# A change to a kernel

A Trainium2 kernel in Tile. Each change is traced through the code before it is run; then its result is given, and at the end why.

## The inputs

From the reference program:

~~~python
D_MODEL = 1024
BATCH = 1
SEQ = 512
DEPTH = 2
GRID_W = 64
CTX_LEN = 256
N_MIXERS = 3
N_HEADS = 16
N_KV_HEADS = 4
HEAD_DIM = 64
Q_PER_KV = N_HEADS // N_KV_HEADS
WINDOW = 128
ATTN_BLOCK = 128
ATTN_SCALE = HEAD_DIM ** -0.5
ROPE_BASE = 10000.0
ROPE_FREQS = HEAD_DIM // 4
CHUNK = 128
GMLP_WIDTH = D_MODEL
GMLP_GROUPS = 8
GMLP_GROUP_DIM = GMLP_WIDTH // GMLP_GROUPS
CONV_WIDTH = 3
N_EXPERTS = 16
N_EXPERT_GROUPS = 4
EXPERTS_PER_GROUP = N_EXPERTS // N_EXPERT_GROUPS
TOP_K = 2
D_EXPERT = 512
MOE_BLOCK = 128
ALPHA = (2 * DEPTH) ** 0.25
BETA = (8 * DEPTH) ** -0.25
LN_EPS = 1e-5
kernel_name = "hybrid_dit_interleaved_moe"
_drawn_inputs = setup_inputs
def setup_inputs(seed: int = 0) -> dict:
    key = jax.random.key(seed)
    keys = jax.random.split(key, 32)
    kgen = (keys[i] for i in range(32))
    D = D_MODEL
    def nrm(shape, scale):
        return jax.random.normal(next(kgen), shape, jnp.float32) * scale
    n_a = len(range(0, DEPTH, N_MIXERS))
    n_b = len(range(1, DEPTH, N_MIXERS))
    n_c = len(range(2, DEPTH, N_MIXERS))
    qkv_width = (N_HEADS + 2 * N_KV_HEADS) * HEAD_DIM
    return {
        "x": nrm((BATCH, SEQ, D), 1.0),
        "c": nrm((BATCH, D), 1.0),
        "ctx": nrm((BATCH, CTX_LEN, D), 1.0),
        "c_ctx": nrm((D,), 1.0),
        "w_mod": nrm((DEPTH, D, 6 * D), 0.5 * D ** -0.5),
        "b_mod": nrm((DEPTH, 6 * D), 0.02),
        "ln1_g": 1.0 + nrm((DEPTH, D), 0.02),
        "ln1_b": nrm((DEPTH, D), 0.02),
        "ln2_g": 1.0 + nrm((DEPTH, D), 0.02),
        "ln2_b": nrm((DEPTH, D), 0.02),
        "router_w": nrm((D, N_EXPERTS), D ** -0.5),
        "router_bias": nrm((N_EXPERTS,), 0.01),
        "moe_w1": nrm((DEPTH, N_EXPERTS, D, D_EXPERT), D ** -0.5),
        "moe_w3": nrm((DEPTH, N_EXPERTS, D, D_EXPERT), D ** -0.5),
        "moe_w2": nrm((DEPTH, N_EXPERTS, D_EXPERT, D), BETA * D_EXPERT ** -0.5),
        "a_w_qkv": nrm((n_a, D, qkv_width), D ** -0.5),
        "a_w_o": nrm((n_a, N_HEADS * HEAD_DIM, D), BETA * (N_HEADS * HEAD_DIM) ** -0.5),
        "a_sink": nrm((n_a, N_HEADS), 0.5),
        "b_w_in": nrm((n_b, D, 2 * GMLP_WIDTH), D ** -0.5),
        "b_b_in": nrm((n_b, 2 * GMLP_WIDTH), 0.02),
        "b_ln_g": 1.0 + nrm((n_b, GMLP_WIDTH), 0.02),
        "b_ln_b": nrm((n_b, GMLP_WIDTH), 0.02),
        "b_w_s": nrm((n_b, GMLP_GROUPS, CHUNK, CHUNK), 0.5 * CHUNK ** -0.5),
        "b_b_s": 1.0 + nrm((n_b, CHUNK, GMLP_GROUPS), 0.02),
        "b_w_out": nrm((n_b, GMLP_WIDTH, D), BETA * GMLP_WIDTH ** -0.5),
        "c_w_in": nrm((n_c, D, 3 * D), D ** -0.5),
        "c_w_conv": nrm((n_c, CONV_WIDTH, D), CONV_WIDTH ** -0.5),
        "c_w_out": nrm((n_c, D, D), BETA * D ** -0.5),
    }
def setup_inputs(seed=0):
    import zlib
    import numpy as np
    out = dict(_drawn_inputs(seed))
    spreads = {}
    factors = {'ctx': 5.907,
     'b_mod': 3.123,
     'a_sink': 64.0,
     'b_b_in': 8.0,
     'b_ln_g': 64.0,
     'b_ln_b': 64.0,
     'b_b_s': 38.935,
     'router_bias': 2.708}
    for name, (base, spread) in spreads.items():
        noise = np.random.default_rng([zlib.crc32(name.encode()), seed]).standard_normal(out[name].shape)
        drawn = base * np.exp(spread * noise) if base else spread * noise
        out[name] = jnp.asarray(drawn.astype(out[name].dtype))
    for name, factor in factors.items():
        out[name] = (out[name] * factor).astype(out[name].dtype)
    return out
~~~

## The kernel

This version passes the check below. Parts that the changes do not touch are left out, as marked.

~~~python
import math
from contextlib import ExitStack
import concourse.bass as bass
import concourse.tile as tile
from concourse import mybir
from concourse._compat import with_exitstack
F32 = mybir.dt.float32
F32R = mybir.dt.float32r
BF = mybir.dt.bfloat16
I32 = mybir.dt.int32
AF = mybir.ActivationFunctionType
OP = mybir.AluOpType
AX = mybir.AxisListType
ALPHA = 4.0 ** 0.25
EPS = 1e-5
D = 1024
T = 512
NT = 4
# ... lines 19 to 24 stand in the diff
def make_consts():
    import numpy as np
    a = np.zeros((128, C_END), np.float32)
    i = np.arange(128)
    a[:, C_ID:C_ID + 128] = np.eye(128)
    a[:, C_MP:C_MP + 128] = np.where(i[None, :] < i[:, None], NEG, 0.0)
# ... lines 31 to 48 left out
    a[:, C_MISC] = i
    a[:, C_MISC + 1:C_MISC + 5] = j[None, :]
    return a
@with_exitstack
def hybrid_kernel(ctx: ExitStack, tc: tile.TileContext, A, out, dbg=None, stop=None):
    nc = tc.nc
# ... lines 55 to 61 stand in the diff
    dr = ctx.enter_context(tc.tile_pool(name="dr", bufs=1, space=bass.MemoryType.DRAM))
    pass
    uid = [0]
    def nid():
        uid[0] += 1
        return uid[0]
    def slot(shape, dt=F32, nm="s"):
        return S.tile(shape, dt, name=f"{nm}{nid()}", tag="s")
    def xslot(shape, dt=F32, nm="x"):
        return XP.tile(shape, dt, name=f"{nm}{nid()}", tag="x")
    def psA():
        return ps.tile([128, 1024], F32, name=f"pa{nid()}", tag="A", bufs=2)
    def psB():
        return ps.tile([128, 512], F32, name=f"pb{nid()}", tag="B", bufs=2)
    def psT(dt=F32):
        return ps.tile([128, 512], dt, name=f"pt{nid()}", tag="T", bufs=2)
# ... lines 78 to 84 stand in the diff
    pieces += [("xT", j) for j in range(4)]
    pieces += [("qkv", j) for j in range(4, 12)]
    pieces += [("mod", 0, j) for j in range(16, 48)]
    pieces += [("mod", 1, j) for j in range(48)]
    pieces += [("wo", j) for j in range(8)]
# ... lines 90 to 100 left out
    pos = {p: i for i, p in enumerate(pieces)}
# ... lines 102 to 104 left out
    LS, LR = [4], [8]
    limit = [pos["moe", 0, E - 1, 11] + 1]
    def issue(n):
        while issued[0] < min(n, limit[0]):
            p = pieces[issued[0]]
            src = A[p[0]]
            for q in p[1:]:
                src = src[q]
            t = slot([128, 1024], F32, "raw")
            SP.dma_start(t, src)
            raws[p] = t
            issued[0] += 1
    def split(src):
        hi = slot([128, 1024], F32R, "wh")
        lo = slot([128, 1024], F32R, "wl")
        SC.copy(hi, src)
        V.tensor_sub(lo, src, hi.bitcast(F32))
        return hi, lo
# ... lines 123 to 133 left out
    def raw(*p):
        i = pos[p]
        used.add(i)
        issue(i + 1)
        return raws[p]
    def hl(*p):
        ensure_split(pos[p] + 1)
        return pairs[p]
    def adv(*p):
        i = pos[p]
        issue(i + 1 + LR[0])
        ensure_split(i + 1 + LS[0])
        issue(i + 1 + LS[0] + LR[0])
    cc = cst.tile([128, C_END], F32, name="cc")
# ... lines 148 to 154 stand in the diff
    rb = cst.tile([128, 16], F32, name="rb")
    SC.dma_start(rb, A["rbias"].to_broadcast([128, 16]))
    rw = cst.tile([128, 8, 16], F32, name="rw")
# ... lines 158 to 163 stand in the diff
    SC.activation(cs[:, :, 16:32], cvec[:, 8:16, None].to_broadcast([128, 8, 16]), AF.Silu)
    sel2 = cst.tile([128, 2], F32R, name="sel2")
    V.tensor_copy(sel2[:, 0:1], cc[:, C_SEL:C_SEL + 1])
    V.tensor_copy(sel2[:, 1:2], cc[:, C_SELX:C_SELX + 1])
    idr = cst.tile([128, 128], F32R, name="idr")
    V.tensor_copy(idr, idf)
# ... lines 170 to 173 left out
    iotab = cst.tile([128, 128], BF, name="iotab")
    V.tensor_copy(iotab, cc[:, C_IOTA:C_IOTA + 128])
    trib = cst.tile([128, 128], BF, name="trib")
    V.tensor_copy(trib, cc[:, C_TRI:C_TRI + 128])
    onesb = cst.tile([128, 128], BF, name="onesb")
    V.memset(onesb, 1.0)
    selr = cst.tile([128, 128], F32R, name="selr")
    V.tensor_copy(selr, cc[:, C_SEL:C_SEL + 128])
    nsink = cst.tile([128, 16], F32, name="nsink")
# ... lines 183 to 190 stand in the diff
        if j % 4 == 0:
            gacc[l] = psB()
        p = gacc[l]
        c0 = (j // 2 % 2) * 256
        for k in range(4):
            PE.matmul(p[32 * k:32 * k + 32, c0:c0 + 256], cs[:, (j % 2) * 4 + k, :], w[:, k * 256:(k + 1) * 256],
                      start=(j % 2 == 0), stop=(j % 2 == 1), skip_group_check=True)
        adv("mod", l, j)
        if j % 4 < 3:
            return
        n = j // 4
        ph = tt2([128, 512], F32R, "gph")
# ... lines 203 to 221 stand in the diff
            SC.dma_start(bm, A["bmod"][l:l + 1, n * 512:(n + 1) * 512])
            r = tt2([1, 512], F32, "gr")
            V.tensor_add(r, q[0:1, :], bm)
            row = l * 4 + (n - 4) // 2
            SC.dma_start(mdr[row:row + 1, (n % 2) * 512:(n % 2) * 512 + 512], r)
    def load_row(ap, nm="row", alloc=slot):
        t = alloc([128, D], F32, nm)
        SC.dma_start(t, ap.to_broadcast([128, D]))
        return t
# ... lines 231 to 248 stand in the diff
        hl("qkv", j)
    for a in range(4):
# ... lines 251 to 257 stand in the diff
        r = slice(i * 128, (i + 1) * 128)
        for j in range(4):
            wh, wl = hl(w, 4 * c + j)
            for kk in range(2):
                k = 2 * j + kk
                hh, hlo = h[k]
                o = slice(kk * 512, kk * 512 + 512)
                PE.matmul(p, hh[:, r], wh[:, o], start=(k == 0), stop=False)
                PE.matmul(p, hh[:, r], wl[:, o], start=False, stop=False)
                PE.matmul(p, hlo[:, r], wh[:, o], start=False, stop=(k == 7))
    def rope(p, t, nh):
        n = nh * 64
        t1 = tt2([128, 512], F32, "rp1")[:, :n]
        t2 = tt2([128, 512], F32, "rp2")[:, :n]
# ... lines 272 to 276 left out
        tv = t2.rearrange("p (h a b i) -> p h a b i", a=2, b=2, i=16)
# ... lines 278 to 305 left out
        V.tensor_tensor(kl, kv_, kh.bitcast(F32), op=OP.subtract)
# ... lines 307 to 319 left out
    LS[0], LR[0] = 4, 5
# ... lines 321 to 324 left out
        for _ in range(n):
# ... lines 326 to 356 left out
    OT = {}
    LR[0] = 6
    def att_unit(t, p, prev):
        lo, hi = max(t - 1, 0), min(t + 2, 4)
# ... lines 361 to 365 left out
        nm = small([128, 8], F32, "nm")
        sums = small([128, 8], F32, "sums")
        pv = att_pv(*prev) if prev else iter(())
        for j in range(8):
# ... lines 370 to 387 left out
            if j % 4 == 3:
                js = slice(j - 3, j + 1)
                es = small([128, 4], F32, "es")
# ... lines 391 to 396 left out
        for _ in pv:
            pass
        return P, list(range(lo, hi)) + [4, 5]
    def att_pv(t, p, P, kbs):
# ... lines 401 to 403 left out
        for i, kb in enumerate(kbs):
            tl = slot([128, 2, 512], F32, "PT")
            for a in range(2):
                pt = psT()
# ... lines 408 to 422 left out
        OT[t, p] = slot([128, 2, 512], F32R, "OT")
# ... lines 424 to 428 left out
            cur = att_unit(t, p, prev)
            prev = (t, p) + cur
            gem(8)
    for _ in att_pv(*prev):
        pass
# ... lines 434 to 440 stand in the diff
        mv = small([128, 2], F32, "mv")
# ... lines 442 to 506 stand in the diff
        si = ss[:, :, :, None].to_broadcast([128, 4, 4, 4])
        V.tensor_tensor(gt, sj, si, op=OP.is_gt)
        V.tensor_tensor(eq, sj, si, op=OP.is_equal)
        V.tensor_tensor(eq, eq, pair[:, None, :, :].to_broadcast([128, 4, 4, 4]), op=OP.mult)
        V.tensor_add(gt, gt, eq)
# ... lines 512 to 520 stand in the diff
        ge = small([128, 4, 4], F32, "rge")
        gj = gs[:, None, :].to_broadcast([128, 4, 4])
        gi = gs[:, :, None].to_broadcast([128, 4, 4])
        V.tensor_tensor(gg, gj, gi, op=OP.is_gt)
        V.tensor_tensor(ge, gj, gi, op=OP.is_equal)
        V.tensor_mul(ge, ge, pair)
        V.tensor_add(gg, gg, ge)
        rg = small([128, 4], F32, "rrg")
# ... lines 529 to 591 stand in the diff
        GP.indirect_dma_start(out=xg, out_offset=None, in_=hdr,
                              in_offset=bass.IndirectOffsetOnAxis(ap=gi, axis=0),
                              bounds_check=T - 1, oob_is_err=False)
        return xg
    def to_xT(xg):
        xt = [slot([128, 8, 128], F32R, "xt") for _ in range(2)]
        for a in range(2):
            pt = psT()
            for k in range(4):
                c = (a * 4 + k) * 128
                PE.transpose(pt[:, k * 128:(k + 1) * 128], xg[:, c:c + 128], idf)
            d = slice(a * 4, a * 4 + 4)
            pv = pt.rearrange("p (k n) -> p k n", k=4)
            SC.copy(xt[0][:, d, :], pv)
            V.tensor_sub(xt[1][:, d, :], pv, xt[0][:, d, :].bitcast(F32))
        return xt
    def gemm1(xt, get, adv):
        p = psA()
        for k in range(8):
            w = get(k)
            for a, b in ((0, 0), (0, 1), (1, 0)):
                for n in range(2):
                    ns = slice(n * 512, n * 512 + 512)
                    PE.matmul(p[:, ns], xt[a][:, k, :], w[b][:, ns], start=(k == 0 and a + b == 0),
                              stop=(k == 7 and a == 1))
            adv(k)
        return p
    def glu(p):
        s = tt2([128, 512], F32, "si")
        SC.activation(s, p[:, :512], AF.Silu)
        V.tensor_mul(s, s, p[:, 512:])
        return s
    def to_hT(s):
        pt = psT()
        for k in range(4):
            PE.transpose(pt[:, k * 128:(k + 1) * 128], s[:, k * 128:(k + 1) * 128], idf)
        hh = tt2([128, 512], F32R, "hh")
        hlo = tt2([128, 512], F32R, "hl")
# ... lines 630 to 637 stand in the diff
            for a, b in ((0, 0), (0, 1), (1, 0)):
                for n in range(2):
# ... lines 640 to 669 stand in the diff
            p = gemm1(xt, lambda j: hl("moe", l, e, j), lambda j: adv("moe", l, e, j))
            s = glu(p)
            if e + 1 < E:
                xt = to_xT(xg)
# ... lines 674 to 679 left out
    def overflow_plan(l):
        R = RT[l]
# ... lines 682 to 686 left out
        V.tensor_scalar(ov, pp, 128.5, None, op0=OP.is_gt)
# ... lines 688 to 694 left out
        V.tensor_reduce(cum, q, axis=AX.X, op=OP.add)
# ... lines 696 to 704 left out
        V.tensor_reduce(jb[:, 0:7], L, axis=AX.X, op=OP.add)
        V.tensor_sub(jb[:, 0:7], iota7, jb[:, 0:7])
        V.tensor_scalar(jb[:, 0:7], jb[:, 0:7], 1.0, -128.0, op0=OP.add, op1=OP.mult)
        ints = small([128, 8], I32, "oint", 1)
        V.tensor_copy(ints[:, 0:7], eb[:, 0:7])
        V.tensor_copy(ints[:, 7:8], cum[:, 15:16])
# ... lines 711 to 738 stand in the diff
            V.tensor_tensor(q, R["key"], e1[:, None, :].to_broadcast([128, 4, 16]), op=OP.mult)
            kb = small([128, 4], F32, "okb", 1)
            V.tensor_reduce(kb, q, axis=AX.X, op=OP.add)
            V.tensor_scalar(kb, kb, R["jb"][:, b:b + 1], None, op0=OP.add)
            ab = small([128, 4, 8], BF, "oab", 1)
            for t in range(4):
                q8 = tt2([128, 8, 16], F32, "oq8")
                V.tensor_tensor(q8, R["aux"][:, t].rearrange("p e c -> p c e"),
                                e1[:, None, :].to_broadcast([128, 8, 16]), op=OP.mult)
# ... lines 748 to 750 left out
            p = psB()
            for t in range(4):
                oh = small([128, 128], BF, "oh", 6)
                V.tensor_scalar(oh, iotab, kb[:, t:t + 1], None, op0=OP.is_equal)
                PE.matmul(p[:, 0:8], oh, ab[:, t, :], start=(t == 0), stop=(t == 3))
# ... lines 756 to 886 stand in the diff
    r = {}
    c = np.ascontiguousarray
    r["x"] = c(g["x"][0].reshape(4, 128, D))
    r["xT"] = c(g["x"][0].T.reshape(4, 2, 128, T).transpose(0, 2, 1, 3).reshape(4, 128, 1024))
    r["cT"] = c(g["ctx"][0].T.reshape(2, 4, 128, 256).transpose(0, 2, 1, 3).reshape(2, 128, 1024))
    r["cvec"] = c(np.concatenate([g["c"][0].reshape(8, 128).T, g["c_ctx"].reshape(8, 128).T], 1))
# ... lines 893 to 899 stand in the diff
    r["rbias"] = c(g["router_bias"].reshape(1, 16))
    r["sink"] = c(g["a_sink"].reshape(1, 16))
    w = g["a_w_qkv"][0].reshape(4, 2, 128, 3, 512)[:, :, :, [2, 0, 1]]
    r["qkv"] = c(w.transpose(3, 0, 2, 1, 4).reshape(12, 128, 1024))
    w = g["a_w_o"][0].reshape(2, 2, 4, 64, 1024).transpose(0, 2, 1, 3, 4).reshape(4, 2, 128, 2, 512)
    r["wo"] = c(w.transpose(3, 0, 2, 1, 4).reshape(8, 128, 1024))
    moe = np.empty((2, E, 12, 128, 1024), np.float32)
# ... lines 907 to 922 left out
def kernel(**inputs):
# ... lines 924 to 927 left out
    A = {k: nc.dram_tensor("in_" + k, a.shape, mybir.dt.from_np(a.dtype), kind="ExternalInput").ap()
# ... lines 929 to 934 left out
~~~

## The check

Each version is built for the chip and then run in the instruction-level simulator with its race detector on. The run must end, and the outputs must be finite and agree with the reference within bounds. A version can fail by a data race, a semaphore race, a deadlock, NaN or inf, wrong values, a read of memory that it has not written, or a refusal by the build. The simulator fills memory that was never written with NaN and refuses most reads of bytes that still belong to an earlier tile. Tile gives a tile its slot at its first write; tiles of one tag take their slots in the order in which the code first writes them, while other ready work may be reordered; a deadlock over slots is found when the kernel is built.

## Change 1, to the kernel above

~~~diff
--- before.py
+++ after.py
@@ -19,6 +19,7 @@
 E = 16
 NEG = -1.0e30
 OOB = 16384.0
+NS = 36
 C_ID, C_MP, C_MN, C_COS, C_SIN, C_IOTA, C_TRI, C_SEL, C_SELX, C_T16, C_PAIR, C_MISC = (
     0, 128, 256, 384, 640, 896, 1024, 1152, 1280, 1408, 1664, 1680)
 C_END = 1712
@@ -55,7 +56,7 @@
     dbg = dbg or {}
     V, SC, PE, GP, SP = nc.vector, nc.scalar, nc.tensor, nc.gpsimd, nc.sync
     cst = ctx.enter_context(tc.tile_pool(name="cst", bufs=1))
-    S = ctx.enter_context(tc.tile_pool(name="s", bufs=36))
+    S = ctx.enter_context(tc.tile_pool(name="s", bufs=NS))
     XP = ctx.enter_context(tc.tile_pool(name="xp", bufs=6))
     sm = ctx.enter_context(tc.tile_pool(name="sm", bufs=1))
     ps = ctx.enter_context(tc.tile_pool(name="ps", bufs=2, space=bass.MemoryType.PSUM))
@@ -78,7 +79,7 @@
     def small(shape, dt=F32, nm="m", bufs=2):
         return sm.tile(shape, dt, name=f"{nm}_{nid()}", tag=nm, bufs=bufs)
     def tt2(shape, dt=F32, nm="t"):
-        return sm.tile(shape, dt, name=f"{nm}_{nid()}", tag="t2", bufs=10)
+        return sm.tile(shape, dt, name=f"{nm}_{nid()}", tag="t2", bufs=9)
     dump = lambda name, ap: SP.dma_start(dbg[name], ap) if name in dbg else None
     pieces = [("mod", 0, j) for j in range(16)]
     pieces += [("cT", 0), ("cT", 1)] + [("qkv", j) for j in range(4)]
@@ -148,7 +149,7 @@
     SC.dma_start(cc, A["consts"])
     cvec = cst.tile([128, 16], F32, name="cvec")
     SC.dma_start(cvec, A["cvec"])
-    bcol = cst.tile([128, 2, 16], F32, name="bcol")
+    bcol = cst.tile([128, 2, 32], F32, name="bcol")
     SC.dma_start(bcol, A["bcol"])
     sinkv = cst.tile([128, 16], F32, name="sinkv")
     SC.dma_start(sinkv, A["sink"].to_broadcast([128, 16]))
@@ -158,6 +159,10 @@
     SC.dma_start(rw, A["rw"])
     binu = cst.tile([128, 8], F32, name="binu")
     SC.dma_start(binu, A["binu"])
+    lncol = cst.tile([128, 2, 4, 8], F32, name="lncol")
+    SC.dma_start(lncol, A["lncol"])
+    onesf = cst.tile([128, 128], F32, name="onesf")
+    GP.memset(onesf, 1.0)
     idf = cc[:, C_ID:C_ID + 128]
     cs = cst.tile([128, 8, 32], F32, name="cs")
     SC.activation(cs[:, :, 0:16], cvec[:, 0:8, None].to_broadcast([128, 8, 16]), AF.Silu)
@@ -183,8 +188,8 @@
     V.tensor_scalar(nsink, sinkv, -1.0, None, op0=OP.mult)
     mdr = dr.tile([8, D], F32, name="mdr")
     hdr = dr.tile([T, D], F32, name="hdr")
-    ydr = dr.tile([2 * T, D], F32, name="ydr")
-    mcol = [cst.tile([128, 16, 2], F32, name=f"mcol{l}") for l in range(2)]
+    zdr = [dr.tile([T, D], F32, name=f"zdr{l}") for l in range(2)]
+    mcol = [cst.tile([128, 32, 2], F32, name=f"mcol{l}") for l in range(2)]
     gacc = {}
     def gemv(l, j):
         w = raw("mod", l, j)
@@ -203,19 +208,21 @@
         pl = tt2([128, 512], F32R, "gpl")
         SC.copy(ph, p)
         V.tensor_sub(pl, p, ph.bitcast(F32))
-        q = psT()
-        if n < 4:
+        if n in (0, 1, 2, 3, 6, 7, 8, 9):
+            q = psT()
             for c in range(4):
                 PE.matmul(q[:, 2 * c:2 * c + 2], ph[:, c * 128:(c + 1) * 128], sel2, start=(c == 0), stop=False,
                           skip_group_check=True)
                 PE.matmul(q[:, 2 * c:2 * c + 2], pl[:, c * 128:(c + 1) * 128], sel2, start=False, stop=True,
                           skip_group_check=True)
-            m = mcol[l][:, n * 4:n * 4 + 4, :]
+            c0 = (n if n < 4 else n - 2) * 4
+            m = mcol[l][:, c0:c0 + 4, :]
             V.tensor_tensor(m, q[:, 0:8].rearrange("p (c t) -> p c t", t=2),
-                            bcol[:, l, n * 4:n * 4 + 4, None].to_broadcast([128, 4, 2]), op=OP.add)
-            if n >= 2:
+                            bcol[:, l, c0:c0 + 4, None].to_broadcast([128, 4, 2]), op=OP.add)
+            if n in (2, 3, 8, 9):
                 V.tensor_scalar(m, m, 1.0, None, op0=OP.add)
-        else:
+        if n >= 4:
+            q = psT()
             PE.matmul(q, selr, ph, start=True, stop=False)
             PE.matmul(q, selr, pl, start=False, stop=True)
             bm = tt2([1, 512], F32, "gb")
@@ -231,18 +238,19 @@
     LS[0], LR[0] = 4, 14
     for j in range(16):
         gemv(0, j)
-    dump("mcol", mcol[0].rearrange("p a b -> p (a b)"))
-    def hsplit(src, hi, lo, l, k, col, n):
+    dump("mcol", mcol[0][:, 0:16].rearrange("p a b -> p (a b)"))
+    def hsplit(src, hi, lo, k, col, n):
+        g, b = mcol[0][:, 8 + k, col:col + 1], mcol[0][:, k, col:col + 1]
         tmp = tt2([128, 512], F32, "ht")[:, :n]
-        V.tensor_scalar(tmp, src, mcol[l][:, 8 + k, col:col + 1], mcol[l][:, k, col:col + 1], op0=OP.mult, op1=OP.add)
-        SC.activation(hi, src, AF.Identity, bias=mcol[l][:, k, col:col + 1], scale=mcol[l][:, 8 + k, col:col + 1])
+        V.tensor_scalar(tmp, src, g, b, op0=OP.mult, op1=OP.add)
+        SC.activation(hi, src, AF.Identity, bias=b, scale=g)
         V.tensor_sub(lo, tmp, hi.bitcast(F32))
     cT, hT = {}, {}
     for a in range(2):
         cr = raw("cT", a)
         hi, lo = slot([128, 4, 256], F32R, "cTh"), slot([128, 4, 256], F32R, "cTl")
         for k in range(4):
-            hsplit(cr[:, k * 256:(k + 1) * 256], hi[:, k, :], lo[:, k, :], 0, a * 4 + k, 1, 256)
+            hsplit(cr[:, k * 256:(k + 1) * 256], hi[:, k, :], lo[:, k, :], a * 4 + k, 1, 256)
             cT[a * 4 + k] = (hi[:, k, :], lo[:, k, :])
         adv("cT", a)
     for j in range(4):
@@ -251,7 +259,7 @@
         xr = raw("xT", a)
         hi, lo = slot([128, 2, 512], F32R, "hTh"), slot([128, 2, 512], F32R, "hTl")
         for k in range(2):
-            hsplit(xr[:, k * 512:(k + 1) * 512], hi[:, k, :], lo[:, k, :], 0, a * 2 + k, 0, 512)
+            hsplit(xr[:, k * 512:(k + 1) * 512], hi[:, k, :], lo[:, k, :], a * 2 + k, 0, 512)
             hT[a * 2 + k] = (hi[:, k, :], lo[:, k, :])
         issue(pos["xT", a] + 1 + LR[0])
     def proj(p, h, i, w, c):
@@ -434,7 +442,7 @@
     gem(96)
     [dump(f"OT{t}{p}", OT[t, p].bitcast(F32).rearrange("p b c -> p (b c)")) for t in range(4) for p in range(2)]
     if stop == "attn": return
-    def ln_hat(z, dst):
+    def ln_stats(z):
         st = small([128, 2, 6], F32, "st")
         for i in range(2):
             V.bn_stats(st[:, i, :], z[:, i * 512:(i + 1) * 512])
@@ -442,65 +450,94 @@
         V.bn_aggr(mv, st)
         v = small([128, 1], F32, "nv")
         V.tensor_scalar(v, mv[:, 1:2], EPS, None, op0=OP.add)
-        sh = small([128, 1], I32, "nsh")
-        V.tensor_scalar(sh, v.bitcast(I32), 1, None, op0=OP.arith_shift_right)
         y = small([128, 1], F32, "ny")
-        V.tensor_scalar(y.bitcast(I32), sh, -1, 0x5F3759DF, op0=OP.mult, op1=OP.add)
+        yi = y.bitcast(I32)
+        V.tensor_scalar(yi, v.bitcast(I32), 1, None, op0=OP.arith_shift_right)
+        V.tensor_scalar(yi, yi, -1, 0x5F3759DF, op0=OP.mult, op1=OP.add)
         u = small([128, 1], F32, "nu")
-        for _ in range(4):
+        for _ in range(3):
             V.scalar_tensor_tensor(u, y, v, y, op0=OP.mult, op1=OP.mult)
             V.tensor_scalar(u, u, -0.5, 1.5, op0=OP.mult, op1=OP.add)
             V.tensor_mul(y, y, u)
         nmr = small([128, 1], F32, "nmr")
         V.scalar_tensor_tensor(nmr, mv[:, 0:1], -1.0, y, op0=OP.mult, op1=OP.mult)
-        SC.activation(dst, z, AF.Identity, bias=nmr, scale=y)
-    X = [xslot([128, D], F32, "x") for _ in range(4)]
-    for t in range(4):
-        SC.dma_start(X[t], A["x"][t])
+        return y, nmr
     RT = {}
     def ln1_rows(l):
         ga = load_row(mdr[l * 4:l * 4 + 1, :])
-        shf = load_row(mdr[l * 4 + 1:l * 4 + 2, :])
-        scf = load_row(mdr[l * 4 + 2:l * 4 + 3, :])
+        G = load_row(mdr[l * 4 + 2:l * 4 + 3, :])
+        B = load_row(mdr[l * 4 + 1:l * 4 + 2, :])
         g1 = load_row(A["ln1_g"][l:l + 1, :])
         b1 = load_row(A["ln1_b"][l:l + 1, :])
-        G = slot([128, D], F32, "row")
-        V.scalar_tensor_tensor(G, scf, 1.0, g1, op0=OP.add, op1=OP.mult)
-        V.scalar_tensor_tensor(scf, scf, 1.0, b1, op0=OP.add, op1=OP.mult)
-        V.tensor_add(scf, scf, shf)
-        return ga, g1, b1, G, scf
-    def out_proj(name, n, lh, z, ga, t):
+        t = slot([128, D], F32, "row")
+        GP.tensor_mul(t, G, b1)
+        GP.tensor_add(B, B, t)
+        GP.tensor_add(B, B, b1)
+        V.scalar_tensor_tensor(G, G, 1.0, g1, op0=OP.add, op1=OP.mult)
+        SC.mul(g1, g1, ALPHA)
+        SC.mul(b1, b1, ALPHA)
+        gc = small([128, 8], F32, "gc", 1)
+        bc = small([128, 8], F32, "bc", 1)
+        V.tensor_mul(gc, mcol[l][:, 24:32, 0], lncol[:, l, 0, :])
+        V.tensor_mul(bc, mcol[l][:, 24:32, 0], lncol[:, l, 1, :])
+        V.tensor_add(bc, bc, mcol[l][:, 16:24, 0])
+        rwg = small([128, 8, 16], F32, "rwg", 1)
+        V.tensor_tensor(rwg, rw, gc[:, :, None].to_broadcast([128, 8, 16]), op=OP.mult)
+        p = psT()
+        for k in range(8):
+            PE.matmul(p[:, 0:16], onesf, rwg[:, k, :], start=(k == 0), stop=(k == 7))
+        q = psT()
+        for k in range(8):
+            PE.matmul(q[:, 0:16], bc[:, k:k + 1].to_broadcast([128, 128]), rw[:, k, :], start=(k == 0), stop=(k == 7))
+        R = {}
+        R["rwg"] = rwg
+        R["se"] = small([128, 16], F32, "Rse", 1)
+        R["be"] = small([128, 16], F32, "Rbe", 1)
+        V.tensor_copy(R["se"], p[:, 0:16])
+        V.tensor_copy(R["be"], q[:, 0:16])
+        R["sel"] = small([128, 4, 16], BF, "Rsel", 1)
+        R["aux"] = small([128, 4, 16, 8], BF, "Raux", 1)
+        R["key"] = small([128, 4, 16], F32, "Rkey", 1)
+        R["gi"] = small([128, 16], I32, "Rgi", 1)
+        R["g"] = small([128, 16], F32, "Rg", 1)
+        GP.tensor_copy(R["aux"][:, :, :, 0], cc[:, C_MISC:C_MISC + 1, None].to_broadcast([128, 4, 16]))
+        GP.tensor_copy(R["aux"][:, :, :, 1], cc[:, C_MISC + 1:C_MISC + 5, None].to_broadcast([128, 4, 16]))
+        GP.memset(R["aux"][:, :, :, 2], 1.0)
+        GP.memset(R["aux"][:, :, :, 6:8], 0.0)
+        RT[l] = R
+        return ga, g1, b1, G, B
+    def out_half(name, n, lh, z, x, ga, t):
         p = psB()
         for j in range(4):
             wh, wl = hl(name, 4 * n + j)
-            for cc_ in range(2):
-                c = j * 2 + cc_
-                o = slice(cc_ * 512, cc_ * 512 + 512)
+            for i in range(2):
+                c = j * 2 + i
+                o = slice(i * 512, i * 512 + 512)
                 PE.matmul(p, lh(t, c, 0), wh[:, o], start=(c == 0), stop=False)
                 PE.matmul(p, lh(t, c, 0), wl[:, o], start=False, stop=False)
                 PE.matmul(p, lh(t, c, 1), wh[:, o], start=False, stop=(c == 7))
         ns = slice(n * 512, n * 512 + 512)
-        tmp = tt2([128, 512], F32, "op")
-        V.tensor_mul(tmp, p, ga[:, ns])
-        V.scalar_tensor_tensor(z[:, ns], X[t][:, ns], ALPHA, tmp, op0=OP.mult, op1=OP.add)
-    def route(l, t, h):
+        V.tensor_mul(z[:, ns], p, ga[:, ns])
+        V.scalar_tensor_tensor(z[:, ns], x[:, ns], ALPHA, z[:, ns], op0=OP.mult, op1=OP.add)
+    def logits(l, z, n, lg):
+        pt = psT()
+        for k in range(4):
+            PE.transpose(pt[:, k * 128:(k + 1) * 128], z[:, n * 512 + k * 128:n * 512 + (k + 1) * 128], idf)
+        zt = tt2([128, 512], F32, "zt")
+        SC.copy(zt, pt)
+        for k in range(4):
+            PE.matmul(lg, zt[:, k * 128:(k + 1) * 128], RT[l]["rwg"][:, n * 4 + k, :], start=(n + k == 0),
+                      stop=(n + k == 4), skip_group_check=True)
+    def route(l, t, lg, rstd, nmr):
         R = RT[l]
-        ht = []
-        for a in range(2):
-            pt = psT()
-            for k in range(4):
-                PE.transpose(pt[:, k * 128:(k + 1) * 128], h[:, (a * 4 + k) * 128:(a * 4 + k + 1) * 128], idf)
-            x_ = tt2([128, 512], F32, "rh")
-            (SC.copy if a == 0 else V.tensor_copy)(x_, pt)
-            ht.append(x_)
-        lg = psB()[:, :16]
-        for k in range(8):
-            PE.matmul(lg, ht[k // 4][:, (k % 4) * 128:(k % 4 + 1) * 128], rw[:, k, :], start=(k == 0), stop=(k == 7))
+        pair = cc[:, C_PAIR:C_PAIR + 16].rearrange("p (a b) -> p a b", a=4)
+        u = small([128, 16], F32, "ru")
+        V.scalar_tensor_tensor(u, R["se"], nmr, R["be"], op0=OP.mult, op1=OP.add)
+        V.scalar_tensor_tensor(u, lg, rstd, u, op0=OP.mult, op1=OP.add)
         s = small([128, 16], F32, "rs")
-        SC.activation(s, lg, AF.Sigmoid)
+        SC.activation(s, u, AF.Sigmoid)
         ss = small([128, 4, 4], F32, "rss")
         V.tensor_add(ss.rearrange("p a b -> p (a b)"), s, rb)
-        pair = cc[:, C_PAIR:C_PAIR + 16].rearrange("p (a b) -> p a b", a=4)
         gt = small([128, 4, 4, 4], F32, "rgt")
         eq = small([128, 4, 4, 4], F32, "req")
         sj = ss[:, :, None, :].to_broadcast([128, 4, 4, 4])
@@ -512,9 +549,8 @@
         rank = small([128, 4, 4], F32, "rrk")
         V.tensor_reduce(rank, gt, axis=AX.X, op=OP.add)
         sel = small([128, 4, 4], F32, "rse")
-        V.tensor_scalar(sel, rank, 1.5, None, op0=OP.is_lt)
         w2 = small([128, 4, 4], F32, "rw2")
-        V.tensor_mul(w2, ss, sel)
+        V.scalar_tensor_tensor(w2, rank, 1.5, ss, op0=OP.is_lt, op1=OP.mult)
         gs = small([128, 4], F32, "rgs")
         V.tensor_reduce(gs, w2, axis=AX.X, op=OP.add)
         gg = small([128, 4, 4], F32, "rgg")
@@ -529,63 +565,45 @@
         V.tensor_reduce(rg, gg, axis=AX.X, op=OP.add)
         win = small([128, 4], F32, "rwn")
         V.tensor_scalar(win, rg, 0.5, None, op0=OP.is_lt)
-        V.tensor_tensor(sel, sel, win[:, :, None].to_broadcast([128, 4, 4]), op=OP.mult)
+        V.scalar_tensor_tensor(sel, rank, 1.5, win[:, :, None].to_broadcast([128, 4, 4]), op0=OP.is_lt, op1=OP.mult)
         sel16 = sel.rearrange("p a b -> p (a b)")
         V.tensor_copy(R["sel"][:, t, :], sel16)
         pp = psB()[:, :16]
         PE.matmul(pp, trib, R["sel"][:, t, :], start=True, stop=(t == 0))
         for a in range(t):
             PE.matmul(pp, onesb, R["sel"][:, a, :], start=False, stop=(a == t - 1))
-        V.tensor_mul(R["aux"][:, t, :, 2], rank.rearrange("p a b -> p (a b)"), sel16)
         g = small([128, 16], F32, "rg")
-        V.tensor_mul(g, s, sel16)
         den = small([128, 1], F32, "rdn")
-        V.tensor_reduce(den, g, axis=AX.X, op=OP.add)
+        V.scalar_tensor_tensor(g, s, 1.0, sel16, op0=OP.mult, op1=OP.mult, accum_out=den)
         V.reciprocal(den, den)
         V.tensor_scalar(g, g, den, None, op0=OP.mult)
         for i in range(3):
-            V.tensor_copy(R["aux"][:, t, :, 4 + i], g)
+            V.tensor_copy(R["aux"][:, t, :, 3 + i], g)
             if i < 2:
-                V.tensor_sub(g, g, R["aux"][:, t, :, 4 + i])
+                V.tensor_sub(g, g, R["aux"][:, t, :, 3 + i])
         V.scalar_tensor_tensor(R["key"][:, t, :], pp, 1.0, sel16, op0=OP.add, op1=OP.mult)
         V.tensor_scalar(R["key"][:, t, :], R["key"][:, t, :], -1.0, None, op0=OP.add)
-    def route_init(l):
-        R = {}
-        R["sel"] = small([128, 4, 16], BF, "Rsel", 1)
-        R["aux"] = small([128, 4, 16, 8], BF, "Raux", 1)
-        R["key"] = small([128, 4, 16], F32, "Rkey", 1)
-        R["gi"] = small([128, 16], I32, "Rgi", 1)
-        R["si"] = small([128, 16], I32, "Rsi", 1)
-        R["g"] = small([128, 16], F32, "Rg", 1)
-        V.tensor_copy(R["aux"][:, :, :, 0], cc[:, C_MISC:C_MISC + 1, None].to_broadcast([128, 4, 16]))
-        V.tensor_copy(R["aux"][:, :, :, 1], cc[:, C_MISC + 1:C_MISC + 5, None].to_broadcast([128, 4, 16]))
-        V.memset(R["aux"][:, :, :, 3], 1.0)
-        V.memset(R["aux"][:, :, :, 7], 0.0)
-        RT[l] = R
-    def slot_index(r, n, gi, si, g):
-        ix = small([128, 4], F32, "six")[:, :n]
-        iv = small([128, 4], F32, "siv")[:, :n]
+    def slot_index(r, n, gi, g):
+        ix = small([128, 6], F32, "six")[:, :n]
+        iv = small([128, 6], F32, "siv")[:, :n]
         V.scalar_tensor_tensor(ix, r[:, :, 1], 128.0, r[:, :, 0], op0=OP.mult, op1=OP.add)
-        V.tensor_scalar(iv, r[:, :, 3], -OOB, OOB, op0=OP.mult, op1=OP.add)
-        V.tensor_add(ix, ix, iv)
-        V.tensor_copy(gi, ix)
-        V.scalar_tensor_tensor(si, r[:, :, 2], 512.0, ix, op0=OP.mult, op1=OP.add)
-        V.tensor_add(g, r[:, :, 4], r[:, :, 5])
-        V.tensor_add(g, g, r[:, :, 6])
-    def slots4(l, a):
+        V.tensor_scalar(iv, r[:, :, 2], -OOB, OOB, op0=OP.mult, op1=OP.add)
+        V.tensor_add(gi, ix, iv)
+        V.tensor_add(g, r[:, :, 3], r[:, :, 4])
+        V.tensor_add(g, g, r[:, :, 5])
+    def slots(l, e0, e1):
         R = RT[l]
+        n = e1 - e0
         p = psB()
-        for i in range(4):
-            e = a * 4 + i
+        for i in range(n):
             for t in range(4):
                 oh = small([128, 128], BF, "oh", 6)
-                V.tensor_scalar(oh, iotab, R["key"][:, t, e:e + 1], None, op0=OP.is_equal)
-                PE.matmul(p[:, i * 8:i * 8 + 8], oh, R["aux"][:, t, e, :], start=(i == 0 and t == 0), stop=(t == 3),
-                          skip_group_check=True)
-        r = small([128, 4, 8], F32, "sr")
-        V.tensor_copy(r.rearrange("p a b -> p (a b)"), p[:, :32])
-        es = slice(a * 4, a * 4 + 4)
-        slot_index(r, 4, R["gi"][:, es], R["si"][:, es], R["g"][:, es])
+                V.tensor_scalar(oh, iotab, R["key"][:, t, e0 + i:e0 + i + 1], None, op0=OP.is_equal)
+                PE.matmul(p[:, i * 8:i * 8 + 8], oh, R["aux"][:, t, e0 + i, :], start=(i == 0 and t == 0),
+                          stop=(t == 3), skip_group_check=True)
+        r = small([128, 6, 8], F32, "sr")[:, :n]
+        V.tensor_copy(r.rearrange("p a b -> p (a b)"), p[:, :n * 8])
+        slot_index(r, n, R["gi"][:, e0:e1], R["g"][:, e0:e1])
     def gather(gi):
         xg = slot([128, D], F32, "xg")
         GP.memset(xg, 0.0)
@@ -630,8 +648,14 @@
         SC.copy(hh, pt)
         V.tensor_sub(hlo, pt, hh.bitcast(F32))
         return hh, hlo
-    scat = {}
-    def gemm2(l, ht, get, adv, g, si, gf):
+    def scatter(l, py, g, gi, gf):
+        ys = slot([128, D], F32, "ys")
+        for n in range(2):
+            ns = slice(n * 512, n * 512 + 512)
+            V.scalar_tensor_tensor(ys[:, ns], py[n], g, gf[:, ns], op0=OP.mult, op1=OP.mult)
+        GP.indirect_dma_start(out=zdr[l], out_offset=bass.IndirectOffsetOnAxis(ap=gi, axis=0), in_=ys,
+                              in_offset=None, bounds_check=T - 1, oob_is_err=False, compute_op=OP.add)
+    def gemm2(ht, get, adv):
         py = [psB(), psB()]
         for k in range(4):
             w = get(8 + k)
@@ -640,30 +664,23 @@
                     PE.matmul(py[n], ht[a][:, k * 128:(k + 1) * 128], w[b][:, n * 512:n * 512 + 512],
                               start=(k == 0 and a + b == 0), stop=(k == 3 and a == 1))
             adv(8 + k)
-        ys = slot([128, D], F32, "ys")
-        for n in range(2):
-            ns = slice(n * 512, n * 512 + 512)
-            V.scalar_tensor_tensor(ys[:, ns], py[n], g, gf[:, ns], op0=OP.mult, op1=OP.mult)
-        st = GP.indirect_dma_start(out=ydr, out_offset=bass.IndirectOffsetOnAxis(ap=si, axis=0), in_=ys,
-                                   in_offset=None, bounds_check=2 * T - 1, oob_is_err=False)
-        for o in scat.setdefault(l, []):
-            tc.declare_no_dep(st.ins, o.ins, reason="disjoint rows")
-        scat[l].append(st)
+        return py
     def moe(l):
         R = RT[l]
         gf = load_row(mdr[l * 4 + 3:l * 4 + 4, :], alloc=xslot)
-        slots4(l, 0)
+        slots(l, 0, 1)
         xg = gather(R["gi"][:, 0:1])
+        slots(l, 1, 4)
         for a in range(1, 4):
-            slots4(l, a)
+            slots(l, 4 * a, 4 * a + 4)
         xt = to_xT(xg)
         overflow_plan(l)
         pend = None
         LS[0], LR[0] = 6, 8
         def fin():
             e, ht = pend
-            gemm2(l, ht, lambda j: hl("moe", l, e, j), lambda j: adv("moe", l, e, j), R["g"][:, e:e + 1],
-                  R["si"][:, e:e + 1], gf)
+            py = gemm2(ht, lambda j: hl("moe", l, e, j), lambda j: adv("moe", l, e, j))
+            scatter(l, py, R["g"][:, e:e + 1], R["gi"][:, e:e + 1], gf)
         for e in range(E):
             if e + 1 < E:
                 xg = gather(R["gi"][:, e + 1:e + 2])
@@ -711,28 +728,16 @@
         R["eb"], R["jb"], R["int"] = eb, jb, ints
     def overflow(l, gf):
         R = RT[l]
-        why = "counts of experts' blocks, bounded by the number of tokens"
+        why = "blocks past the first of an expert: their count and experts are bounded by the number of tokens"
         n = nc.values_load(R["int"][0:1, 7:8], min_val=0, max_val=7, skip_runtime_bounds_check_because=why)
-        def block(b):
+        wr = {}
+        def fetch(b):
             ew = nc.values_load(R["int"][0:1, b:b + 1], engines=[mybir.EngineType.SP], min_val=0, max_val=E - 1,
                                 skip_runtime_bounds_check_because=why)
-            wr, wp, ni, nsp = {}, {}, [0], [0]
-            def fetch(j):
-                while ni[0] < min(j, 12):
-                    wr[ni[0]] = slot([128, 1024], F32, "raw")
-                    SP.dma_start(wr[ni[0]], A["moe"][l, bass.ds(ew, 1), ni[0]].rearrange("a p n -> (a p) n"))
-                    ni[0] += 1
-            def get(j):
-                fetch(j + 1)
-                while nsp[0] <= j:
-                    wp[nsp[0]] = split(wr[nsp[0]])
-                    nsp[0] += 1
-                return wp[j]
-            def adv_(j):
-                fetch(j + 7)
-                if j + 3 < 12:
-                    get(j + 3)
-            fetch(6)
+            for j in range(12):
+                wr[b, j] = slot([128, 1024], F32, "raw")
+                SP.dma_start(wr[b, j], A["moe"][l, bass.ds(ew, 1), j].rearrange("a p n -> (a p) n"), cond=n > b)
+        def block(b):
             e1 = small([128, 16], F32, "oe1", 1)
             V.tensor_scalar(e1, cc[:, C_IOTA:C_IOTA + 16], R["eb"][:, b:b + 1], None, op0=OP.is_equal)
             q = tt2([128, 4, 16], F32, "obq")
@@ -756,131 +761,164 @@
             r = small([128, 1, 8], F32, "osr", 1)
             V.tensor_copy(r.rearrange("p a b -> p (a b)"), p[:, :8])
             gi = small([128, 1], I32, "ogi", 1)
-            si = small([128, 1], I32, "osi", 1)
             g = small([128, 1], F32, "og", 1)
-            slot_index(r, 1, gi, si, g)
-            xt = to_xT(gather(gi))
-            ht = to_hT(glu(gemm1(xt, get, adv_)))
-            gemm2(l, ht, get, adv_, g, si, gf)
-        def nest(b):
+            slot_index(r, 1, gi, g)
+            xg = gather(gi)
+            xt = slot([128, 8, 128], F32, "xt")
+            for a in range(2):
+                pt = psT()
+                for k in range(4):
+                    c = (a * 4 + k) * 128
+                    PE.transpose(pt[:, k * 128:(k + 1) * 128], xg[:, c:c + 128], idf)
+                (SC.copy if a else V.tensor_copy)(xt[:, a * 4:a * 4 + 4, :], pt.rearrange("p (k n) -> p k n", k=4))
+            p = psA()
+            for k in range(8):
+                for i in range(2):
+                    ns = slice(i * 512, i * 512 + 512)
+                    PE.matmul(p[:, ns], xt[:, k, :], wr[b, k][:, ns], start=(k == 0), stop=(k == 7))
+            s = glu(p)
+            pt = psT()
+            for k in range(4):
+                PE.transpose(pt[:, k * 128:(k + 1) * 128], s[:, k * 128:(k + 1) * 128], idf)
+            ht = tt2([128, 512], F32, "hh")
+            SC.copy(ht, pt)
+            py = [psB(), psB()]
+            for k in range(4):
+                for i in range(2):
+                    PE.matmul(py[i], ht[:, k * 128:(k + 1) * 128], wr[b, 8 + k][:, i * 512:i * 512 + 512],
+                              start=(k == 0), stop=(k == 3))
+            scatter(l, py, g, gi, gf)
+        fetch(0)
+        for b in range(7):
+            if b < 6:
+                fetch(b + 1)
             with tc.If(n > b):
                 block(b)
-                if b < 6:
-                    nest(b + 1)
-        nest(0)
-    def combine(l):
-        g2 = load_row(A["ln2_g"][l:l + 1, :])
-        b2 = load_row(A["ln2_b"][l:l + 1, :])
+    def mix_out(l, name, X, lh):
+        ga, g1, b1, G, B = ln1_rows(l)
+        for j in range(8):
+            hl(name, j)
+        LS[0], LR[0] = 0, 6
+        adv(name, 7)
         for t in range(4):
-            yt = [slot([128, D], F32, "yt") for _ in range(2)]
-            for i in range(2):
-                SP.dma_start(yt[i], ydr[i * T + t * 128:i * T + (t + 1) * 128, :])
-            z = yt[0]
-            V.tensor_add(z, z, yt[1])
-            V.scalar_tensor_tensor(z, X[t], ALPHA, z, op0=OP.mult, op1=OP.add)
-            ln_hat(z, z)
-            V.tensor_mul(z, z, g2)
-            V.tensor_add(X[t], z, b2)
-            if l == 1:
-                SP.dma_start(out[0, t * 128:(t + 1) * 128, :], X[t])
-    def mix_out(l, name, lh):
-        ga, g1, b1, G, B = ln1_rows(l)
-        route_init(l)
-        zz = []
-        LS[0], LR[0] = 4, 4
-        rt = []
-        for n in range(2):
-            for t in range(4):
-                if n == 0:
-                    zz.append(slot([128, D], F32, "z"))
-                z = zz[t]
-                out_proj(name, n, lh, z, ga, t)
-                if n == 0 and t == 0:
-                    adv(name, 3)
-                if n == 1 and t == 3:
-                    adv(name, 7)
-                if rt:
-                    rt.pop()()
-                if n:
-                    ln_hat(z, z)
-                    h = slot([128, D], F32, "h")
-                    V.tensor_mul(h, z, G)
-                    V.tensor_add(h, h, B)
-                    SP.dma_start(hdr[t * 128:(t + 1) * 128, :], h)
-                    GP.tensor_mul(z, z, g1)
-                    GP.tensor_add(X[t], z, b1)
-                    rt.append(lambda t=t, h=h: route(l, t, h))
-        rt.pop()()
-    mix_out(0, "wo", lambda t, c, s: OT[t, c // 4][:, s, (c % 4) * 128:(c % 4 + 1) * 128])
-    [dump(f"x1_{t}", X[t]) for t in range(4)]
+            z = slot([128, D], F32, "z")
+            lg = psB()[:, :16]
+            for n in range(2):
+                out_half(name, n, lh, z, X[t], ga, t)
+            for n in range(2):
+                logits(l, z, n, lg)
+            rstd, nmr = ln_stats(z)
+            route(l, t, lg, rstd, nmr)
+            SC.activation(z, z, AF.Identity, bias=nmr, scale=rstd)
+            h = slot([128, D], F32, "h")
+            V.tensor_mul(h, z, G)
+            V.tensor_add(h, h, B)
+            SC.dma_start(hdr[t * 128:(t + 1) * 128, :], h)
+            GP.tensor_mul(z, z, g1)
+            GP.tensor_add(z, z, b1)
+            GP.dma_start(zdr[l][t * 128:(t + 1) * 128, :], z)
+            dump(f"x{2 * l + 1}_{t}", z)
+    X = [xslot([128, D], F32, "x") for _ in range(4)]
+    for t in range(4):
+        SC.dma_start(X[t], A["x"][t])
+    mix_out(0, "wo", X, lambda t, c, s: OT[t, c // 4][:, s, (c % 4) * 128:(c % 4 + 1) * 128])
     if stop == "mix0": return
     moe(0)
-    combine(0)
-    [dump(f"x2_{t}", X[t]) for t in range(4)]
-    if stop == "layer0": return
-    LS[0], LR[0] = 4, 6
-    gT = {}
-    for k in range(8):
-        if k % 2 == 0:
-            hi, lo = slot([128, 2, 512], F32R, "gh"), slot([128, 2, 512], F32R, "gl")
-        pt = psT()
-        for t in range(4):
-            PE.transpose(pt[:, t * 128:(t + 1) * 128], X[t][:, k * 128:(k + 1) * 128], idf)
-        hsplit(pt, hi[:, k % 2, :], lo[:, k % 2, :], 1, k, 0, 512)
-        gT[k] = (hi[:, k % 2, :], lo[:, k % 2, :])
+    g2 = load_row(A["ln2_g"][0:1, :])
+    b2 = load_row(A["ln2_b"][0:1, :])
     binv = load_row(A["binv"])
     lng = load_row(A["blng"])
     lnb = load_row(A["blnb"])
-    vv = [slot([128, D], F32, "v") for _ in range(4)]
-    for n in range(2):
-        ns = slice(n * 512, n * 512 + 512)
-        for t in range(4):
+    gc = small([128, 8], F32, "gc2", 1)
+    bc = small([128, 8], F32, "bc2", 1)
+    V.tensor_mul(gc, mcol[1][:, 8:16, 0], lncol[:, 0, 2, :])
+    V.tensor_mul(bc, mcol[1][:, 8:16, 0], lncol[:, 0, 3, :])
+    V.tensor_add(bc, bc, mcol[1][:, 0:8, 0])
+    gT = [(slot([128, 2, 512], F32R, "gh"), slot([128, 2, 512], F32R, "gl")) for _ in range(4)]
+    X = []
+    vv = []
+    gk = {k: (gT[k // 2][0][:, k % 2, :], gT[k // 2][1][:, k % 2, :]) for k in range(8)}
+    LS[0], LR[0] = 0, 6
+    issue(pos["winv", 7] + 1)
+    for t in range(4):
+        x = xslot([128, D], F32, "x")
+        SP.dma_start(x, zdr[0][t * 128:(t + 1) * 128, :])
+        rstd, nmr = ln_stats(x)
+        SC.activation(x, x, AF.Identity, bias=nmr, scale=rstd)
+        ts = slice(t * 128, (t + 1) * 128)
+        for a in range(2):
+            pt = psT()
+            for k in range(4):
+                c = (a * 4 + k) * 128
+                PE.transpose(pt[:, k * 128:(k + 1) * 128], x[:, c:c + 128], idf)
+            tmp = tt2([128, 512], F32, "ht")
+            for k in range(4):
+                kk = a * 4 + k
+                V.tensor_scalar(tmp[:, k * 128:(k + 1) * 128], pt[:, k * 128:(k + 1) * 128], gc[:, kk:kk + 1],
+                                bc[:, kk:kk + 1], op0=OP.mult, op1=OP.add)
+            for b in range(2):
+                hi, lo = gT[a * 2 + b]
+                tv = tmp[:, b * 256:(b + 1) * 256].rearrange("p (k n) -> p k n", k=2)
+                SC.copy(hi[:, :, ts], tv)
+                V.tensor_sub(lo[:, :, ts], tv, hi[:, :, ts].bitcast(F32))
+        GP.tensor_mul(x, x, g2)
+        GP.tensor_add(x, x, b2)
+        dump(f"x2_{t}", x)
+        X.append(x)
+        v = slot([128, D], F32, "v")
+        for n in range(2):
             p = psB()
-            proj(p, gT, t, "winv", n)
-            if t == 0:
-                adv("winv", 4 * n + 3)
-            v = vv[t]
+            proj(p, gk, t, "winv", n)
+            ns = slice(n * 512, n * 512 + 512)
             V.tensor_add(v[:, ns], p, binv[:, ns])
-            SC.activation(v[:, ns], v[:, ns], AF.Gelu_apprx_tanh)
-            if n:
-                ln_hat(v, v)
-                V.tensor_mul(v, v, lng)
-                V.tensor_add(v, v, lnb)
+        SC.activation(v, v, AF.Gelu_apprx_tanh)
+        rstd, nmr = ln_stats(v)
+        SC.activation(v, v, AF.Identity, bias=nmr, scale=rstd)
+        V.tensor_mul(v, v, lng)
+        V.tensor_add(v, v, lnb)
+        vv.append(v)
+    if stop == "layer0": return
     bsr = load_row(A["bs"])
-    uT = []
+    wsr = raw("ws")
+    LS[0], LR[0] = 2, 4
+    gated = []
     for f in range(8):
         wh, wl = hl("winu", f)
         p = psB()
         for k in range(8):
             ws = slice(k * 128, k * 128 + 128)
-            PE.matmul(p, wh[:, ws], gT[k][0], start=(k == 0), stop=False)
-            PE.matmul(p, wh[:, ws], gT[k][1], start=False, stop=False)
-            PE.matmul(p, wl[:, ws], gT[k][0], start=False, stop=(k == 7))
+            PE.matmul(p, wh[:, ws], gk[k][0], start=(k == 0), stop=False)
+            PE.matmul(p, wh[:, ws], gk[k][1], start=False, stop=False)
+            PE.matmul(p, wl[:, ws], gk[k][0], start=False, stop=(k == 7))
         adv("winu", f)
-        if f % 2 == 0:
-            uT.append(slot([128, 2, 512], F32, "uT"))
-        SC.activation(uT[f // 2][:, f % 2, :], p, AF.Gelu_apprx_tanh, bias=binu[:, f:f + 1])
-    wsr = raw("ws")
-    adv("ws")
-    gated = []
-    for g in range(8):
-        p = psB()
+        uT = tt2([128, 512], F32, "uT")
+        SC.activation(uT, p, AF.Gelu_apprx_tanh, bias=binu[:, f:f + 1])
+        p = psT()
         for t in range(4):
-            PE.matmul(p[:, t * 128:(t + 1) * 128], vv[t][:, g * 128:(g + 1) * 128],
-                      wsr[:, g * 128:(g + 1) * 128], start=(t == 0), stop=(t == 3), skip_group_check=True)
+            PE.matmul(p[:, t * 128:(t + 1) * 128], vv[t][:, f * 128:(f + 1) * 128],
+                      wsr[:, f * 128:(f + 1) * 128], start=(t == 0), stop=(t == 3), skip_group_check=True)
         tm = tt2([128, 512], F32, "sg")
         V.tensor_tensor(tm.rearrange("p (t n) -> p t n", t=4), p.rearrange("p (t n) -> p t n", t=4),
-                        bsr[:, None, g * 128:(g + 1) * 128].to_broadcast([128, 4, 128]), op=OP.add)
-        V.tensor_mul(tm, tm, uT[g // 2][:, g % 2, :])
+                        bsr[:, None, f * 128:(f + 1) * 128].to_broadcast([128, 4, 128]), op=OP.add)
+        V.tensor_mul(tm, tm, uT)
         gp = slot([128, 2, 512], F32R, "gp")
         SC.copy(gp[:, 0, :], tm)
         V.tensor_sub(gp[:, 1, :], tm, gp[:, 0, :].bitcast(F32))
         gated.append(gp)
-    mix_out(1, "wout", lambda t, c, s: gated[c][:, s, t * 128:(t + 1) * 128])
-    [dump(f"x3_{t}", X[t]) for t in range(4)]
+    mix_out(1, "wout", X, lambda t, c, s: gated[c][:, s, t * 128:(t + 1) * 128])
     if stop == "mix1": return
     moe(1)
-    combine(1)
+    g2 = load_row(A["ln2_g"][1:2, :])
+    b2 = load_row(A["ln2_b"][1:2, :])
+    for t in range(4):
+        x = slot([128, D], F32, "o")
+        SP.dma_start(x, zdr[1][t * 128:(t + 1) * 128, :])
+        rstd, nmr = ln_stats(x)
+        SC.activation(x, x, AF.Identity, bias=nmr, scale=rstd)
+        eng = GP if t < 2 else V
+        eng.tensor_mul(x, x, g2)
+        eng.tensor_add(x, x, b2)
+        SP.dma_start(out[0, t * 128:(t + 1) * 128, :], x)
 def host_arrays(inputs):
     import numpy as np
     g = {k: np.asarray(v) for k, v in inputs.items() if not k.startswith("c_w_")}
@@ -893,7 +931,9 @@
     w = g["w_mod"].reshape(2, 2, 4, 128, 24, 256).transpose(0, 4, 1, 3, 2, 5)
     r["mod"] = c(w.reshape(2, 48, 128, 1024))
     r["bmod"] = c(g["b_mod"])
-    r["bcol"] = c(g["b_mod"][:, :2048].reshape(2, 16, 128).transpose(2, 0, 1))
+    r["bcol"] = c(g["b_mod"].reshape(2, 6, 8, 128)[:, [0, 1, 3, 4]].reshape(2, 32, 128).transpose(2, 0, 1))
+    ln = np.stack([g["ln1_g"], g["ln1_b"], g["ln2_g"], g["ln2_b"]], 1)
+    r["lncol"] = c(ln.reshape(2, 4, 8, 128).transpose(3, 0, 1, 2))
     for n in ("ln1_g", "ln1_b", "ln2_g", "ln2_b"):
         r[n] = c(g[n])
     r["rw"] = c(g["router_w"].reshape(8, 128, 16).transpose(1, 0, 2))
~~~

### Trace

1. The diff in order.
- `NS = 36`; `S` keeps 36 buffers. `t2` goes from 10 buffers to 9. `bcol` and `mcol` grow to 32 columns; `lncol` and `onesf` are new.
- `ydr` becomes `zdr[l]`, of T rows.
- `gemv`: column path also for n = 6..9, row path for n >= 4.
- `hsplit` loses its `l`; `ln_hat` becomes `ln_stats` with three Newton steps.
- `ln1_rows`: GP work, `rwg`, `se`, `be`, and the setup from `route_init`.
- `out_half`, `logits`, `route`: router logits come from z before normalisation. `slot_index` and `slots` drop `si`.
- `scatter` adds into `zdr[l]`; the `declare_no_dep` goes.
- `overflow`: conditional fetches, two blocks deep, flat `If`s.
- `mix_out`: all eight weight pieces are split first, then `LS=0, LR=6`, one pass over t.
- Layer 1 front end and the final LN are rewritten; `host_arrays` adds `lncol` and a wider `bcol`.

2. `gemv` columns. n = 6,7 give c0 = 16,20 and n = 8,9 give 24,28. The host picks chunks [0,1,3,4] of `b_mod`, so 16..23 is the second shift and 24..31 the second scale, and `n in (2, 3, 8, 9)` adds one to the scales. `mdr` rows: n=6 gives row 1, n=8 row 2, n=10 row 3. `ln1_rows` takes G from row 2 and B from row 1. The mapping closes.

3. Router algebra. logits = rstd*(z·rwg) + nmr*se + be, with se the sum of `rwg` through `onesf`, and be from `bc`. In `logits`, `n + k == 0` is true only at (0,0), and `n + k == 4` only at (1,3), since k stops at 3. Start and stop fall on the right matmuls. PSUM: A takes 4 banks, B 2, T 2, in total 8. Per t, `psB` is first written as half 0, half 1, `lg`, `pp`. Each gets a bank when the one two before is drained, and no bank is asked for while both are held by something later.

4. `aux` columns. 0 is the partition index, 1 the t index, 2 is 1.0, 3..5 are the split gates, 6:8 zero. `slot_index` reads 0, 1, 2 and 3..5. Every column is written under the same name before `slots` reads it. Empty slots get index 16384, beyond T-1, and are dropped.

5. `scatter` with `compute_op=OP.add`. Does it race with the DMA that fills `zdr[l]`, or with another expert's add? The Trainium skill warns that nothing holds an accumulating DMA's bytes between its read and its write, so a wait is needed. With `declare_no_dep` removed, Tile sees write after write on one tensor `zdr[l]` and orders each pair by semaphore. Within one DMA an expert's tokens are distinct. The add is issued from GpSimd, as the skill requires for accumulation. It closes.

6. `overflow` slots. `fetch(0)` and `fetch(1)` take 24 of `s`; block 0 adds `xg`, `xt`, `ys`, making 27. `fetch(2)` reuses slots that block 0 releases. The conditional load and its readers share `n > b`, so an unloaded tile is never read. Under 36, this holds.

7. Layer 1 front end. Rows g2, b2, binv, lng, lnb: 5. Raws: 8. `gT`: 8, `gh` and `gl` four times. Each split adds two slots and frees one raw, so after eight pieces there are 5+8+16 = 29, then four `v` make 33. Closed. In the winu loop at f=7: gT 8, vv 4, bsr 1, ws 1, gated 8 = 22, plus a handful of pairs and raws: one piece split ahead (2), four raws, the current pair 2, so 30. Closed.

8. `mix_out`, layer 0. Question: with eight pieces split at once, does the tag `s` hold? Rows ga, G, B, g1, b1: 5 (t is released). Pairs: 8 x 2 = 16. `OT`: 8. `adv(name, 7)` runs `issue(i + 1 + 6)`, after which 6 raws are held before any z. Sum 35. z of t=0 is the 36th. h wants a 37th, but `lh` reads `OT[t, c // 4]`; after both halves of t=0, `OT[0,0]` and `OT[0,1]` have no reader left, so two slots return. h gets one. t=1: z takes the other or z0's slot. Layer 0 goes through.

9. `mix_out`, layer 1. Same five rows, 16 pair slots and 6 raws. Here `lh` is `gated[c][:, s, t * 128:(t + 1) * 128]`: each `gp` is indexed by c and serves every t, so all 8 stay until t=3. Before z: 5+16+8+6 = 35. z at t=0: 36. Then `h = slot(...)` and `V.tensor_mul(h, z, G)` is its first write. Who can return a slot?
- The rows, pairs and `gated` are read again at t = 1..3.
- z is read by that very multiply and by `GP.tensor_mul(z, z, g1)` after it.
- The 6 raws are freed by their splits, which come in `moe(1)` with fresh tiles of the same tag, first written after h.
Nothing can be returned before h is written.

10. Does the reordering of ready work help? First writes within one tag follow code order: raws before z0, z0 before h0, h0 before z1. The matmuls of t=3, which would free pairs and `gated`, need z1 and z2, which stand behind h0. The cycle is closed. Could `limit[0]` hold the raws back? It starts at the end of moe 0; the line raising it is left out, but it must be raised for `winv`, and how far is not printed. The old code's layer 1 count, with LR = 4, is 8+5+16+4 raws plus three z = 36 just before z3, where the matmuls of t=3 release the first four pairs. That sum fits 36 exactly with moe raws in flight, so it does not contradict the count here.

11. Remaining places. The final LN takes two rows and the `o` tiles, few slots. `X` in layer 1 takes `xslot`s: four x plus a `gf`, within 6. `den` comes from `accum_out` and is written before `reciprocal`.

12. The weighing. Values, PSUM and DMA ordering closed. The one open cycle is `s` at layer 1: 37 tiles wanted at h0 against `NS = 36`, the same on every schedule provided the prefetch limit covers moe 1. The forecast is a deadlock over slots, found at build, with the unseen limit line as the remaining doubt.

Verdict before the run: it deadlocks (chance of passing: 17 in 100).

### Result

The version deadlocked.

~~~text
DeadlockException: Deadlock detected!
Tile h2333_9579 (needed by I-9580, InstTensorTensor from kernel.py::814) is waiting for a slot of tag 's' of pool 's' (bufs=36); all of that tag's slots are held by gp2209_9028, gp2216_9070, gp2223_9112, gp2231_9156, gp2239_9200, gp2247_9244, gp2253_9284, gp2261_9328, raw2297_9420, raw2298_9422, raw2299_9424, raw2300_9426, raw2301_9428, raw2302_9430, row2262_9331, row2263_9333, row2264_9335, row2265_9337, row2266_9339, wh2255_9312, wh2280_9386, wh2282_9390, wh2284_9394, wh2286_9398, wh2289_9404, wh2292_9410, wh2295_9416, wl2256_9313, wl2281_9387, wl2283_9391, wl2285_9395, wl2287_9399, wl2290_9 [cut]
If the tiles on a line above must be live at the same time, raise bufs= for their tag or give some of them another tag.
  line 971, in kernel: with tile.TileContext(nc) as tc:
~~~

## Trying a fix

Step 9 found it: `h2333_9579` is the 37th claimant of tag `s` (bufs=36) in layer 1, behind the printed `gp`, `raw`, `row` and pair holders; the list is cut before its end. A repair must free one slot before `h`, and the prefetch in `mix_out`, `LR[0] = 6`, is the only movable holder.

~~~diff
--- before.py
+++ after.py
@@ -799,5 +799,5 @@
         for j in range(8):
             hl(name, j)
-        LS[0], LR[0] = 0, 6
+        LS[0], LR[0] = 0, 4
         adv(name, 7)
         for t in range(4):
~~~

With four expert raws, layer 1 counts 5 rows, 16 pair tiles, 8 `gp` and 4 raws, 33 in all; z makes 34 and h 35. The next z can take the spare slot, and later tiles take what the two stores release. Layer 0 only loses two holders, and `moe` sets its own distances. The risk left is a fault after this point that the deadlock hid: values, or the overflow fetches moved outside their `If`. Chance of passing: 84 in 100.

The patched version passed the check.

The pass agrees with the count of 35 tiles against `bufs=36` and shows that nothing else fails the check; the version was not run on a chip. The patch cures the fault for the check. It gives up two raws of prefetch, also in layer 0, which had room. The cause calls `LR[0] = 6` "the only movable holder", which is false: z could use `xslot`, where by count four x leave two of six slots. By the same count one raw fewer would have been enough: with `LR[0] = 5`, h is the 36th tile.

## Why change 1 failed

The deciding rule is the builder's, stated under "The check": first writes within one tag follow code order. So h0 must get its slot before z1 to z3, and before the trips that would release the pairs and `gp`.

Before the change, the pieces were read in two groups, one in each of two passes. h was first written in the second pass, when the first four pairs could be returned: 5 rows, 8 `gp`, 4 z, 8 pair tiles and 4 raws made 29, and h was the 30th.

On a chip. The build stops while the instructions are being ordered, so no program exists and nothing reaches a chip.

The trace in hindsight. The forecast of change 1 was right. Step 9 decided it, and the six raws listed also remove step 10's doubt about `limit[0]`: the limit did not keep the prefetch back. Step 8's reason why layer 0 escapes fits too, since the held tiles are `gp`, not `OT`. The patched version left the other parts of the change as they were and passed, so the deadlock hid no second fault that the check finds.

To carry over. When a loop is reordered so that all weight pieces stay split across it, add up the tiles of that tag still to be read, by this trip or a later one, plus the prefetched raws, up to the first write of each new tile, and do it separately for each call: operands freed per trip in one layer may live for the whole loop in another.
